# A change to a kernel

A Trainium2 kernel in Tile. Each change is traced through the code before it is run; then its result is given, and at the end why.

## The inputs

From the reference program:

~~~python
D_MODEL = 1024
BATCH = 1
SEQ = 512
DEPTH = 1
GRID_W = 64
CTX_LEN = 256
HEAD_DIM = 64
A_HEADS = 4
A_KV_HEADS = 2
A_WIDTH = A_HEADS * HEAD_DIM
A_KV_WIDTH = A_KV_HEADS * HEAD_DIM
HY_WIDTH = 256
HY_ORDER = 2
HY_IN = (HY_ORDER + 1) * HY_WIDTH
HY_BANDS = 16
HY_EMB_DIM = 1 + 2 * HY_BANDS
HY_HIDDEN = 64
HY_FILTER_CH = 2 * HY_ORDER * HY_WIDTH
HY_FAST_DECAY = 0.3
HY_SLOW_DECAY = 1.5
HY_TARGET = 1e-2
D_HEADS = 4
D_VALUE_DIM = 2 * HEAD_DIM
D_WIDTH = D_HEADS * D_VALUE_DIM
D_QK_WIDTH = D_HEADS * 2 * HEAD_DIM
MIX_WIDTH = A_WIDTH + HY_WIDTH + D_WIDTH
IN_SPLITS = (A_WIDTH, A_WIDTH + A_KV_WIDTH, A_WIDTH + 2 * A_KV_WIDTH, A_WIDTH + 2 * A_KV_WIDTH + HY_IN, A_WIDTH + 2 * A_KV_WIDTH + HY_IN + D_QK_WIDTH, A_WIDTH + 2 * A_KV_WIDTH + HY_IN + 2 * D_QK_WIDTH)
IN_WIDTH = A_WIDTH + 2 * A_KV_WIDTH + HY_IN + 2 * D_QK_WIDTH + D_WIDTH
D_FF = 2816
ROPE_THETA = 10000.0
Q_BLOCK = 128
EPS = 1e-6
kernel_name = 'hybrid_parallel_heads_flow_block'
~~~

The reference program's inputs, by name, type and shape:

~~~text
x: float32 [1, 512, 1024]
c: float32 [1, 1024]
ctx: float32 [1, 256, 1024]
c_ctx: float32 [1024]
norm1_g: float32 [1, 1024]
norm2_g: float32 [1, 1024]
w_mod: float32 [1, 1024, 6144]
b_mod: float32 [1, 6144]
w_in: float32 [1, 1024, 2816]
qn_a: float32 [1, 64]
kn_a: float32 [1, 64]
qn_d: float32 [1, 64]
kn_d: float32 [1, 64]
lam_q1: float32 [1, 64]
lam_k1: float32 [1, 64]
lam_q2: float32 [1, 64]
lam_k2: float32 [1, 64]
hy_conv_w: float32 [1, 3, 768]
hy_conv_b: float32 [1, 768]
hy_fw1: float32 [1, 33, 64]
hy_fb1: float32 [1, 64]
hy_fw2: float32 [1, 64, 64]
hy_fb2: float32 [1, 64]
hy_fw3: float32 [1, 64, 1024]
hy_fb3: float32 [1, 1024]
hy_freq: float32 [1, 64]
hy_bias: float32 [1, 2, 256]
g_out: float32 [1, 1024]
w_out: float32 [1, 1024, 1024]
w_up: float32 [1, 1024, 5632]
ffn_conv_w: float32 [1, 3, 2816]
ffn_conv_b: float32 [1, 2816]
w_down: float32 [1, 2816, 1024]
~~~

## The kernel

This version passes the check below. Parts that the changes do not touch are left out, as marked.

~~~python
import math
import numpy as np
import concourse.bass as bass
import concourse.tile as tile
from concourse import mybir
F32 = mybir.dt.float32
F32R = mybir.dt.float32r
AF = mybir.ActivationFunctionType
ALU = mybir.AluOpType
AX = mybir.AxisListType
PSUM = bass.MemoryType.PSUM
NOSYNC = mybir.DependencyInfo(mybir.DependencyClass.NoSync, mybir.DependencyReason.DATA)
P = 128
# ... lines 14 to 22 stand in the diff
D = 1024
T = 512
TC = 256
NK = D // P
# ... lines 27 to 33 left out
def block_kernel(tc, x, ctxt, small, ffs, wmod1, wmod2, whyd, wqkvd, woutd, wupd, wdownd,
                 fw1d, fw2d, fw3d, hbiasd, gains, identd, zTd, decayd, dftd, coefd, roped, out):
    nc = tc.nc
    V, S, G, T_ = nc.vector, nc.scalar, nc.gpsimd, nc.tensor
    dma = nc.sync.dma_start
    def pool(name, bufs=1, side="left", space=None):
# ... lines 40 to 49 left out
    def close(p):
        p_close.pop(id(p)).__exit__(None, None, None)
    def f(ap):
        return ap.bitcast(F32)
    def hi_of(dst, src, eng):
        if eng == "a":
            return S.copy(dst, src)
        elif eng == "v":
            V.tensor_copy(dst, src)
        else:
            G.tensor_scalar(dst, src, 1.0, 0.0, ALU.mult, ALU.add)
    def lo_of(dst, src, hi, eng):
        e = V if eng == "v" else G
        return e.tensor_tensor(dst, src, f(hi), ALU.subtract)
    def mm3(o, ah, al, bh, bl, start, stop):
        i0 = T_.matmul(o, ah, bh, start=start, stop=False)
        T_.matmul(o, ah, bl, start=False, stop=False)
        return i0, T_.matmul(o, al, bh, start=False, stop=stop)
    class Bank:
        def __init__(self, tile_):
            self.t, self.last = tile_, None
        def mm3(self, o, ah, al, bh, bl, stop):
            i0, i1 = mm3(o, ah, al, bh, bl, self.last is None, stop)
            if self.last is not None:
                tc.add_manual_dep(i0.ins, self.last.ins.name, NOSYNC, reason="order in the bank")
            self.last = i1
    cst = pool("cst")
    wp = pool("wp")
    tmp = pool("tmp")
    raw1 = pool("raw1")
    qk = pool("qk", side="right")
    dfp = pool("dfp", side="right")
    psB = pool("psB", space=PSUM)
    def pa(name):
        return psB.tile([P, 512], F32, tag="a", bufs=3, name=name)
# ... lines 85 to 91 stand in the diff
        def __init__(self, pl, units, heng, leng, rb=3, hb=2, tag="w", rpl=None):
            self.pl, self.units, self.heng, self.leng = pl, units, heng, leng
            self.rb, self.hb, self.tag = rb, hb, tag
            self.rpl, self.rtag = (rpl, "wr") if rpl is not None else (pl, tag + "r")
            self.raw, self.split = {}, {}
        def load(self, i):
            if i < len(self.units) and i not in self.raw:
                r = self.rpl.tile([P, 1024], F32, tag=self.rtag, bufs=self.rb, name=f"{self.tag}r{i}")
                dma(r, self.units[i])
                self.raw[i] = r
        def prep(self, i):
            if i < len(self.units) and i not in self.split:
                self.load(i)
                r = self.raw[i]
                h = self.pl.tile([P, 1024], F32R, tag=self.tag + "h", bufs=self.hb, name=f"{self.tag}h{i}")
                l = self.pl.tile([P, 1024], F32R, tag=self.tag + "l", bufs=self.hb, name=f"{self.tag}l{i}")
# ... lines 108 to 120 left out
    dma(smA, small)
    ident = cst.tile([P, P], F32, name="ident")
    dma(ident, identd)
    zT = fil1.tile([33, T], F32, name="zT")
    dma(zT, zTd)
    fw1 = fil1.tile([33, 64], F32, name="fw1")
    dma(fw1, fw1d)
    mraw = {}
    def mod1_load(*units):
        for i in units:
            mraw[i] = raw1.tile([P, 2048], F32, tag="r", bufs=4, name=f"mraw{i}")
            ins = dma(mraw[i], wmod1[i])
# ... lines 133 to 135 left out
    for h_ in range(2):
        dma(fw2[64 * h_:64 * h_ + 64], fw2d)
    fw3 = fil1.tile([65, 1024], F32, name="fw3")
    dma(fw3, fw3d)
# ... lines 140 to 143 left out
    dma(decay, decayd.rearrange("(a p) c -> p a c", p=P))
    mod1_load(1)
    hbias = fil.tile([1, 512], F32, name="hbias")
    dma(hbias, hbiasd)
    mod1_load(2)
    ones = cst.tile([P, P], F32, name="ones")
    V.memset(ones, 1.0)
    epsc = cst.tile([P, 1], F32, name="epsc")
    V.memset(epsc, EPS)
    mhalf = cst.tile([P, 64], F32, name="mhalf")
    V.memset(mhalf, -0.5)
    def rstd_of(o, ss, n, k):
        G.tensor_scalar(o, ss, 1.0 / n, EPS, ALU.mult, ALU.add)
        G.tensor_tensor(o, o, mhalf[:, :k], ALU.pow)
    cols = cst.tile([P, NCOL], F32, name="cols")
    t0 = pt("smAT")
    T_.transpose(t0[:, :NCOL], smA, ident[:NCOL, :NCOL])
    V.tensor_copy(cols, t0[:, :NCOL])
    sv = cst.tile([P, 16], F32, name="sv")
    S.activation(sv, cols[:, C_C:C_C + 16], AF.Silu)
    scol = fil.tile([P, 8, 32], F32, name="scol")
    G.memset(scol, 0.0)
# ... lines 166 to 173 left out
    def ftmp(name):
        return fil.tile([P, 512], F32, tag="tmp", bufs=8, name=name)
    def sin_layer(dst, ps, bcol, name):
        ar, kk = ftmp(name + "a")[:, :256], ftmp(name + "k")[:, :256]
        V.tensor_scalar(ar, ps, cols[:, bcol:bcol + 1], cols[:, C_FREQ:C_FREQ + 1], ALU.add, ALU.mult)
        V.tensor_scalar(kk, ar, 1.0 / TWO_PI, MAGIC, ALU.mult, ALU.add)
        V.tensor_scalar(kk, kk, -MAGIC, None, ALU.add)
        for cw in (CW1, CW2, CW3):
            V.scalar_tensor_tensor(ar, kk, -cw, ar, ALU.mult, ALU.add)
        ins = V.tensor_scalar(ar, ar, PI_LO, -PI_LO, ALU.min, ALU.max)
# ... lines 184 to 190 stand in the diff
    def mod1_columns():
        t0 = pt("modT")
        for i in range(4):
            T_.transpose(t0[:, i * P:(i + 1) * P], msb[:, i * P:(i + 1) * P], ident)
        return t0.rearrange("p (i j m) -> p i j m", i=4, j=4)[:, :, :, 0:2]
    dft = {}
    names = ("ce", "se", "co", "so", "ceT", "seT")
    def load_dft(g):
        if g < 2:
            stage = qk.tile([P, 4, 256], F32, tag=("yhn", "qa")[g], bufs=1, name=f"dft_{g}").rearrange("p a c -> p (a c)")
        else:
            stage = wp.tile([P, 1024], F32, tag="wr", bufs=3, name=f"dft_{g}")
        st = stage.rearrange("p (m a f) -> p m a f", m=2, a=2)
        dma(st, dftd[2 * g:2 * g + 2].rearrange("m (a p) f -> p m a f", p=P))
        h = dfp.tile([P, 2, 2, 256], F32R, name=f"dfh{g}")
        l = dfp.tile([P, 2, 2, 256], F32R, name=f"dfl{g}")
        hi_of(h, st, "a")
        lo_of(l, st, h, "p")
        for j in range(2):
            dft[names[2 * g + j]] = (h[:, j], l[:, j])
    ss = cst.tile([P, 6], F32, name="ss1")
    sx = cst.tile([P, 2, 6], F32, name="sx1")
    rs = cst.tile([P, 6], F32, name="rs1")
    xn = {}
    def x_load(a):
        xn[a] = big(f"xo{a}")
        dma(xn[a], x[a * P:(a + 1) * P, :] if a < 4 else ctxt[(a - 4) * P:(a - 3) * P, :])
    def normalise(a):
# ... lines 219 to 221 left out
        for j in range(2):
            junk = ftmp(f"xs{a}{j}") if a < 4 else hm_of(f"xs{a}{j}")
            S.activation(junk, xo[:, j * 512:(j + 1) * 512], AF.Square, accum_out=sx[:, j, a:a + 1])
        G.tensor_tensor(ss[:, a:a + 1], sx[:, 0, a:a + 1], sx[:, 1, a:a + 1], ALU.add)
        rstd_of(rs[:, a:a + 1], ss[:, a:a + 1], D, 1)
        G.tensor_scalar(xo, xo, rs[:, a:a + 1], 0.0, ALU.mult, ALU.add)
# ... lines 228 to 233 left out
    def fold_of(kind, i):
        src = sd[:, :, "sd".index(kind)]
        for nm, op, e in (("p", ALU.add, V), ("m", ALU.subtract, G if i else V)):
            o = ftmp(f"fp{kind}{nm}{i}")
            e.tensor_tensor(o, src[:, i], src[:, i + 2], op)
            h = fop.tile([P, 512], F32R, tag=f"fh{nm}{i}", bufs=1, name=f"fh{kind}{nm}{i}")
# ... lines 240 to 243 left out
    def transform(o, mat, m, src, parts=(1, 0)):
        mh, ml = dft[mat]
# ... lines 246 to 249 left out
    def spectrum(kind, mt, parts=(1, 0)):
# ... lines 251 to 259 left out
        if kind == "s":
# ... lines 261 to 263 left out
        for dst, cc, cs_ in todo:
            S.activation(dst, oc, AF.Copy, scale=coef[:, mt, cc:cc + 1])
            V.scalar_tensor_tensor(dst, os_, coef[:, mt, cs_:cs_ + 1], dst, ALU.mult, ALU.add)
    def transposed(grp, dh, dl, v, hm_tile):
        n = len(grp) * P
        for k in range(NK):
            t0 = pt(f"xT{v}{k}")
            for j, a in enumerate(grp):
                T_.transpose(t0[:, j * P:(j + 1) * P], xn[a][:, k * P:(k + 1) * P], ident)
            hm = hm_tile(f"hm{v}{k}")
            if k % 2:
                last[2] = V.tensor_scalar(hm[:, :n], t0[:, :n], gs1[:, v, k:k + 1], modc[:, k, v:v + 1], ALU.mult, ALU.add)
            else:
                S.activation(hm[:, :n], t0[:, :n], AF.Identity, scale=gs1[:, v, k:k + 1], bias=modc[:, k, v:v + 1])
            last[3] = hi_of(dh[:, k], hm[:, :n], "a")
            last[4 + k % 2] = lo_of(dl[:, k], hm[:, :n], dh[:, k], "p" if k % 2 else "v")
            yield
    order = tc.manual_schedule(engines={mybir.EngineType.PE})
    order.__enter__()
    lower, upper = slice(0, 64), slice(64, P)
    t0 = pa("f1")
    for h_, sl in ((0, lower), (1, upper)):
        T_.matmul(t0[sl, :256], fw1, zT[:, h_ * 256:(h_ + 1) * 256], start=True, stop=True)
# ... lines 287 to 289 left out
    h2 = fil1.tile([65, T], F32, name="h2")
    V.memset(h2[64:65], 1.0)
    t0 = pa("f2")
    for sl in (lower, upper):
        T_.matmul(t0[sl, :256], fw2[sl], h1[sl], start=True, stop=True)
# ... lines 295 to 300 left out
    dma(coef, coefd.rearrange("(m p) c -> p m c", p=P))
    mod1_load(4)
    for a in (2, 3):
        x_load(a)
    mod1_load(5)
    load_dft(1)
# ... lines 307 to 313 stand in the diff
            t0 = pa(f"f3_{a}{d}")
            T_.matmul(t0, h2[:, a * P:(a + 1) * P], fw3s[:, d], start=True, stop=True)
            V.tensor_tensor(sd[:, a, d].rearrange("p (o c) -> p o c", o=2), t0.rearrange("p (o c) -> p o c", o=2),
                            decay[:, a:a + 1, :].broadcast_to([P, 2, 256]), ALU.mult)
        habs = [ftmp(f"habs{a}{d}") for d in range(2)]
        for d in range(2):
            S.activation(habs[d], sd[:, a, d], AF.Abs)
# ... lines 321 to 323 left out
    def filter_norm(n):
        T_.matmul(l1, ones, hsum[aorder[n]], start=n == 0, stop=n == 3)
# ... lines 326 to 338 left out
    close(fil1)
# ... lines 340 to 344 left out
    V.scalar_tensor_tensor(hbias, l1[0:1], EPS, hbias, ALU.add, ALU.mult)
# ... lines 346 to 349 left out
    S.activation(nrm, l1, AF.Identity, bias=epsc)
# ... lines 351 to 361 left out
    S.copy(msb, mps)
# ... lines 363 to 366 left out
    modc = cst.tile([P, 16, 2], F32, name="modc")
# ... lines 368 to 394 left out
    yhn = qk.tile([P, 4, 256], F32, tag="yhn", bufs=1, name="yhn")
# ... lines 396 to 398 left out
    shy = Stream(wp, [whyd[i] for i in range(6)], lambda i: "a", lambda i: "v")
    with tc.issue_after(last[0].ins), tc.issue_after(loaded.ins):
        shy.get(0)
    for u in range(6):
# ... lines 403 to 410 left out
        ut = hyp.tile([P, T], F32, tag="ut", bufs=2, name=f"ut{u}")
        wc = lambda j: cols[:, C_HW + 6 * j + u:C_HW + 6 * j + u + 1]
        S.activation(ut, o, AF.Identity, bias=cols[:, C_HB + u:C_HB + u + 1], scale=wc(1))
        V.scalar_tensor_tensor(ut[:, 1:], o[:, :-1], wc(0), ut[:, 1:], ALU.mult, ALU.add)
        V.scalar_tensor_tensor(ut[:, :-1], o[:, 1:], wc(2), ut[:, :-1], ALU.mult, ALU.add)
        fo = hyp.tile([P, T], F32, tag="fo", bufs=1, name=f"ufo{u}")
# ... lines 417 to 423 left out
        t0 = pt(f"hyT{u}")
        for j in range(4):
            T_.transpose(t0[:, j * P:(j + 1) * P], fo[:, j * P:(j + 1) * P], ident)
# ... lines 427 to 434 left out
    with tc.issue_after(hT_end[0].ins), tc.issue_after(hT_end[1].ins):
        for a in (4, 5):
            normalise(a)
    for _ in transposed((4, 5), cTh, cTl, 1, hm_of):
# ... lines 439 to 445 stand in the diff
            cm, co_, sm, so_ = (("ce", 0, "se", 2), ("co", 2, "so", 0))[par]
            transform(vv[:, :256], cm, m, lambda i: (pmh[:, co_ + i], pml[:, co_ + i]))
            transform(vv[:, 256:], sm, m, lambda i: (pmh[:, so_ + i], pml[:, so_ + i]))
            v2 = vv.rearrange("p (w c) -> p w c", w=2)
            a1 = A14[:, 0:2, oc] if mt == 0 else A14[:, mt + 1:mt + 2, oc].broadcast_to([P, 2, 256])
            t1 = hyp.tile([P, 2, 256], F32, tag="t1", bufs=2, name=f"t1{order}{mt}")
            t2 = hyp.tile([P, 2, 256], F32, tag="t2", bufs=2, name=f"t2{order}{mt}")
# ... lines 453 to 456 left out
            yh_ = hyp.tile([P, 2, 256], F32R, tag="yh", bufs=2, name=f"yh{order}{mt}")
            yl_ = hyp.tile([P, 2, 256], F32R, tag="yl", bufs=2, name=f"yl{order}{mt}")
            hi_of(yh_, t1, "a")
            lo_of(yl_, t1, yh_, "p")
            for w_, (dst, mat) in enumerate((("P", "ceT"), ("M", "seT")) if par == 0 else (("M", "coT"), ("P", "soT"))):
                mh, ml = dft[mat]
                for tt in range(2):
                    sl = slice(tt * P, (tt + 1) * P)
                    PM[dst].mm3(PM[dst].t[:, tt * 256:(tt + 1) * 256], mh[:, m, sl], ml[:, m, sl],
                                yh_[:, w_], yl_[:, w_], mt == 3 and tt == 1)
        ms = hyp.tile([P, 512], F32, tag="t1", bufs=2, name=f"ms{order}")
        S.copy(ms, PM["M"].t)
        r = yhn if order else xg[0]
        fl = lambda t, a: t[:, a:a + 2].rearrange("p a c -> p (a c)")
        for a, op, e in ((0, ALU.add, V), (2, ALU.subtract, G)):
            t = hyp.tile([P, 512], F32, tag="t2", bufs=2, name=f"pm{order}{a}")
            V.tensor_tensor(t, PM["P"].t, ms, op)
            e.tensor_tensor(fl(r, a), t, fl(xg[order], a), ALU.mult)
# ... lines 475 to 485 left out
    ssh = cst.tile([P, 4], F32, name="ssh")
    for a in range(4):
        t = hyp.tile([P, 512], F32, tag="t1", bufs=2, name=f"yhsq{a}")
        S.activation(t[:, :256], yhn[:, a], AF.Square, accum_out=ssh[:, a:a + 1])
    rsh = cst.tile([P, 4], F32, name="rsh")
    rstd_of(rsh, ssh, 256, 4)
    for a in range(4):
        G.tensor_scalar(yhn[:, a], yhn[:, a], rsh[:, a:a + 1], 0.0, ALU.mult, ALU.add)
    close(hyp)
    close(dfp)
    yp = pool("yp", side="right")
    wx = pool("wx", side="right")
    vy = pool("vy", side="right")
    qd = qk.tile([P, 4, 512], F32, tag="qd", bufs=1, name="qd")
    qa = qk.tile([P, 4, 256], F32, tag="qa", bufs=1, name="qa")
    kd = [vy.tile([P, 6, 256], F32, tag=f"kd{i}", bufs=1, name=f"kd{i}") for i in range(2)]
    ka = vy.tile([P, 6, P], F32, name="ka")
    gbc = tmp.tile([P, 4, 64], F32, name="gbc")
    for i in range(4):
        dma(gbc[:, i, :], gains[i:i + 1, :].broadcast_to([P, 64]))
    rope = tmp.tile([P, 2, 4, 64], F32, name="rope")
    dma(rope, roped.rearrange("s (a p) d -> p s a d", p=P))
    def tables(i):
        a = tmp.tile([P, 4, 64], F32, tag="cg", bufs=2, name=f"cg{i}")
        b = tmp.tile([P, 4, 64], F32, tag="sg", bufs=2, name=f"sg{i}")
        gb = gbc[:, i:i + 1, :].broadcast_to([P, 4, 64])
        with tc.issue_after(hT_end[1].ins):
            G.tensor_tensor(a, rope[:, 0], gb, ALU.mult)
            G.tensor_tensor(b, rope[:, 1], gb, ALU.mult)
        return a, b
    def y_tile(name):
# ... lines 517 to 531 stand in the diff
        lo_of(ql, t0, qh, "v")
        dma(f(qs[0:64, 0]), f(qh[0:64]))
        dma(f(qs[64:P, 0]), f(ql[0:64]))
        dma(f(qs[0:64, 1]), f(ql[64:P]))
# ... lines 536 to 564 stand in the diff
            for j in range(2):
                hr = slice(64 * j, 64 * j + 64)
# ... lines 567 to 587 stand in the diff
    lp = cst.tile([P, 4], F32, name="lp")
    V.tensor_tensor(lp[:, 0:1], cols[:, C_LAM:C_LAM + 1], cols[:, C_LAM + 1:C_LAM + 2], ALU.mult)
    V.tensor_tensor(lp[:, 1:2], cols[:, C_LAM + 2:C_LAM + 3], cols[:, C_LAM + 3:C_LAM + 4], ALU.mult)
    t0 = pt("lamps")
    T_.matmul(t0[:, :2], ones, lp[:, 0:2], start=True, stop=True)
    V.tensor_copy(lp[:, 0:2], t0[:, :2])
    V.memset(lp[:, 2:4], math.e)
    G.tensor_tensor(lp[:, 0:2], lp[:, 2:4], lp[:, 0:2], ALU.pow)
    V.tensor_tensor(nlam, lp[:, 1:2], lp[:, 0:1], ALU.subtract)
    V.tensor_scalar(nlam, nlam, -LAM_INIT, None, ALU.add)
    Vt = []
    m2 = pool("m2", side="right")
# ... lines 600 to 605 stand in the diff
        if n == m2s["end"]:
            return
        m2s["n"] = n + 1
        g, k = n // NK, n % NK
        r = m2s["pl"].tile([P, D], F32, tag="mr", bufs=2, name=f"mraw{g}{k}")
        dma(r, wmod2[g, k])
        if k == 0:
            m2s["a"] = m2s["pl"].tile([P, D], F32, tag="ma", bufs=1, name=f"macc{g}")
            V.tensor_scalar(m2s["a"], r, sv[:, 0:1], None, ALU.mult)
        else:
            V.scalar_tensor_tensor(m2s["a"], r, sv[:, k:k + 1], m2s["a"], ALU.mult, ALU.add)
        if k == NK - 1:
            def due(a=m2s["a"]):
                t0 = m2s["ps"](f"mc{g}")
# ... lines 620 to 626 stand in the diff
    corder = (0, 1, 4, 2, 3, 5, 6, 7)
    tabs = {}
    for ci, ch in enumerate(corder):
        kv = ch in (2, 3, 5, 6, 7)
# ... lines 631 to 641 stand in the diff
                th, tl = (hTh, hTl) if b < 2 else (cTh, cTl)
                for j in range(2):
                    tt = (2 * b + j) if b < 2 else j
                    sl = slice(tt * P, (tt + 1) * P)
                    for kk in range(4):
# ... lines 647 to 652 stand in the diff
            kt0 = 2 + 2 * b if lat else 0
            bv = bank.rearrange("p (j g d) -> p j g d", j=2, g=4)
            b2 = bank.rearrange("p (j c) -> p j c", j=2)
            if ch in (0, 1, 2, 3, 4, 5):
# ... lines 657 to 663 left out
                t512 = lambda nm: big(f"{nm}{ch}{b}")[:, :2 * ngr * 64].rearrange("p (j g d) -> p j g d", j=2, g=ngr)
                sq = t512("sq")
                S.activation(sq, src, AF.Square)
                s8 = tmp.tile([P, 2, ngr], F32, tag="s8", bufs=2, name=f"s8{ch}{b}")
                V.tensor_reduce(s8, sq, AX.X, ALU.add)
                r8 = tmp.tile([P, 2, ngr], F32, tag="r8", bufs=2, name=f"r8{ch}{b}")
                rstd_of(r8.rearrange("p j g -> p (j g)"), s8.rearrange("p j g -> p (j g)"), 64, 2 * ngr)
                if isq:
                    G.tensor_scalar(r8, r8, QK_SCALE, 0.0, ALU.mult, ALU.add)
                if isq:
                    dst = (qa[:, 2 * b:2 * b + 2, :] if ch == 4 else qd[:, 2 * b:2 * b + 2, ch * 256:(ch + 1) * 256])
                elif ch == 5:
                    dst = ka[:, kt0:kt0 + 2, :]
                else:
                    dst = kd[ch - 2][:, kt0:kt0 + 2, :]
                dst4 = dst.rearrange("p j (g d) -> p j g d", d=64)
                r4 = r8.rearrange("p j g -> p j g").unsqueeze(3).broadcast_to([P, 2, ngr, 64])
                if lat:
                    ra, rb = t512("ra"), t512("rb")
                    for tg, tab in zip((ra, rb), tabs[ti]):
                        tb = tab[:, 2 * b:2 * b + 2, :].unsqueeze(2).broadcast_to([P, 2, ngr, 64])
                        V.tensor_tensor(tg, src, tb, ALU.mult)
                    swp = rb.rearrange("p j g (i w) -> p (j g i) w", w=2)[:, :, ::-1]
                    ras = ra.rearrange("p j g (i w) -> p (j g i) w", w=2)
                    G.tensor_tensor(ras, ras, swp, ALU.add)
                    G.tensor_tensor(dst4, ra, r4, ALU.mult)
                else:
# ... lines 691 to 693 left out
                    G.tensor_tensor(dst4, ra, r4, ALU.mult)
            if ch == 5:
                if b == 0:
                    for i in range(2):
                        t = vy.tile([P, 6, P], F32, name=f"va{i}")
                        G.memset(t, 0.0)
                        Vt.append(t)
                for i in range(2):
                    cs = slice(128 + 64 * i, 192 + 64 * i)
                    S.copy(Vt[i][:, kt0:kt0 + 2, 64 * i:64 * i + 64], b2[:, :, cs])
            if ch >= 6:
                if b == 0:
                    Vt += [vy.tile([P, 6, P], F32, tag=f"vd{ch}{i}", bufs=1, name=f"vd{ch}{i}") for i in range(2)]
                for i in range(2):
# ... lines 708 to 716 stand in the diff
    close(tmp)
    psC = pool("psC", space=PSUM)
    att = pool("att")
    def ps_y(name):
        return psC.tile([P, 512], F32, tag="y", bufs=1, name=name)
    def ps_t(name):
# ... lines 723 to 741 stand in the diff
            t = vy.tile([P, 2, 6, P], F32R, tag=f"kd{j}", bufs=1, name=f"vas{j}")
            hi_of(t[:, 0], Vt[j], "a")
            yield
            lo_of(t[:, 1], Vt[j], t[:, 0], "p")
            va_split.append(t)
            yield
    def at_tiles(m, kind, name):
        at = att.tile([P, 6, 256], F32R if kind == "a" else F32, tag="at", bufs=3, name="at" + name)
        if kind == "d":
            return at, None
        return at, [vy.tile([P, 3, 256], F32R, tag=f"vd{6 + m % 2}{i}", bufs=1, name=f"al{i}{name}") for i in range(2)]
    def natural(name, ysb):
        t0 = ps_t("yn" + name)
        for tt in range(4):
            T_.transpose(t0[:, tt * P:(tt + 1) * P], ysb[:, tt * P:(tt + 1) * P], ident)
        return t0
    def y3(name):
        return att.tile([P, 512], F32, tag="y3", bufs=3, name=name)
    Y = [None] * 8
    def y_out(slot, name, yn, rev=False):
        t0 = ps_t("yT" + name)
        for tt in range(4):
            T_.transpose(t0[:, tt * P:(tt + 1) * P], yn(tt), ident)
        yt = y_tile(f"Y{slot}")
# ... lines 766 to 769 left out
        for sl, h, l in parts:
            S.activation(h, t0[:, sl], AF.Copy, scale=gc)
        yield
# ... lines 773 to 775 left out
        yield
    def finish_d(h, yps, rr):
        ysb = y3(f"ysbd{h}")
        S.copy(ysb, yps)
        yield
        yn0 = natural(f"d{h}", ysb)
        yn, sq = y3(f"ynd{h}"), y3(f"ysqd{h}")
        S.copy(yn, yn0)
        S.activation(sq, yn, AF.Square)
        yield
        v4 = lambda t: t.rearrange("p (a d) -> p a d", a=4)
        s4 = att.tile([P, 3, 4], F32, tag="s4", bufs=2, name=f"s4d{h}")
        V.tensor_reduce(s4[:, 0], v4(sq), AX.X, ALU.add)
        V.tensor_tensor(s4[:, 1], rr[:, :, 0], rr[:, :, 0], ALU.mult)
        V.tensor_tensor(s4[:, 0], s4[:, 0], s4[:, 1], ALU.mult)
        rstd_of(s4[:, 2], s4[:, 0], P, 4)
        yield
        yield
        V.scalar_tensor_tensor(s4[:, 2], s4[:, 2], 1.0 - LAM_INIT, rr[:, :, 0], ALU.mult, ALU.mult)
        V.tensor_tensor(v4(yn), v4(yn), s4[:, 2].unsqueeze(2).broadcast_to([P, 4, P]), ALU.mult)
        yield
        yield from y_out(4 + h, f"d{h}", lambda tt: yn[:, tt * P:(tt + 1) * P])
    sta = att.tile([P, 4, 4], F32, name="sta")
    rra = att.tile([P, 4, 4], F32, name="rra")
    sa = att.tile([P, 3, 4], F32, name="sa")
    yna = {}
    def finish_a(b, yps):
        V.reciprocal(rra[:, :, 2 * b:2 * b + 2], sta[:, :, 2 * b:2 * b + 2])
        ysb = y3(f"ysba{b}")
        S.copy(ysb, yps)
        yield
        yn0 = natural(f"a{b}", ysb)
        yield
        yn = att.tile([P, 4, 2, 64], F32, name=f"yna{b}")
        V.tensor_tensor(yn, yn0.rearrange("p (a j d) -> p a j d", a=4, j=2),
                        rra[:, :, 2 * b:2 * b + 2].unsqueeze(3).broadcast_to([P, 4, 2, 64]), ALU.mult)
        yield
        sq = y3(f"ysqa{b}").rearrange("p (a c) -> p a c", a=4)
        S.activation(sq, yn.rearrange("p a j d -> p a (j d)"), AF.Square)
        yield
        V.tensor_reduce(sa[:, b], sq, AX.X, ALU.add)
        yna[b] = yn
        if b == 1:
            V.tensor_tensor(sa[:, 0], sa[:, 0], sa[:, 1], ALU.add)
            rstd_of(sa[:, 2], sa[:, 0], 256, 4)
            yield
            yield
            for b_ in range(2):
                yv = yna[b_].rearrange("p a j d -> p a (j d)")
                V.tensor_tensor(yv, yv, sa[:, 2].unsqueeze(2).broadcast_to([P, 4, P]), ALU.mult)
                yield
                yield from y_out(b_, f"a{b_}", lambda tt: yv[:, tt])
    steps = []
    for i, (kind, h) in enumerate(jobs):
        if kind == "d":
# ... lines 831 to 837 stand in the diff
        nm = f"{kind}{h}{tt}{j}{jj}"
# ... lines 839 to 863 stand in the diff
        if tt % 2 == 0 and hh == 0:
            state["at", n // 2] = at_tiles(n // 2, kind, nm)
        at, al = state["at", n // 2]
        sl = slice((tt % 2) * P, (tt % 2 + 1) * P)
        t0 = ps_t("T" + nm)
        for i in range(3):
            T_.transpose(t0[:, i * P:(i + 1) * P], p_[:, (3 * hh + i) * P:(3 * hh + i + 1) * P], ident)
# ... lines 871 to 873 left out
        if al:
            later.append(lambda: lo_of(al[hh][:, :, sl], tv, hi, "v"))
    def values(n):
        i, kind, h, tt, j = steps[n]
        hf_ = tt // 2
        at, al = state["at", n // 2]
        if ("y", i) not in state:
            state["y", i] = ps_y(f"y{kind}{h}")
        yps = state["y", i]
        o = yps[:, hf_ * 256:(hf_ + 1) * 256]
        for kt in range(3 * (tt % 2), 3 * (tt % 2) + 3):
            if kind == "d":
                T_.matmul(o, Vt[2 + h][:, kt], at[:, kt], start=kt == 0, stop=kt == 5)
            else:
                v = va_split[j]
# ... lines 889 to 895 stand in the diff
    def start(g):
        running.append(g)
    def advance():
        for g in list(running):
            try:
                next(g)
            except StopIteration:
                running.remove(g)
    wo = {}
    po = {}
    korder = (4, 5, 6, 7, 2, 3, 0, 1)
    def wo_unit(n_):
# ... lines 908 to 920 stand in the diff
    def po_of(tt, n):
        if (tt, n) not in po:
            if n:
                po[tt, n] = (ps_y, ps_t, ps_s, ps_y)[tt](f"o{tt}{n}")[:, :512]
            else:
                o = ps_s(f"o{tt}{n}")
                po[tt, n], po[tt + 1, n] = o[:, :512], o[:, 512:]
        return po[tt, n]
    def accumulate(tt, n, i0, i1):
        sl = slice(tt * P, (tt + 1) * P)
        for i in range(i0, i1):
# ... lines 932 to 939 stand in the diff
    order.__enter__()
    while n < len(steps) + D_V:
# ... lines 942 to 948 stand in the diff
            b = HY_AT.index(n)
            start(y_out(2 + b, f"h{b}", lambda tt, b=b: yhn[:, tt, b * P:(b + 1) * P], rev=True))
        late = n >= LATE
        if late:
            if on(D_T):
                for hh in range(2):
                    transposes(n - D_T, held[n - D_T][0], hh)
                held.pop(n - D_T)
            if n - 1 in waiting:
                held[n - 1] = waiting.pop(n - 1)()
            if on(D_C):
                combine(n - D_C, held[n - D_C])
            while later:
                later.pop(0)()
# ... lines 963 to 967 left out
        else:
            held[n] = front(n, 0)()
            if on(D_C):
                combine(n - D_C, held[n - D_C])
            advance()
            if on(D_T):
                transposes(n - D_T, held[n - D_T][0], 0)
            held[n] += front(n, 1)()
            if on(D_T):
                transposes(n - D_T, held.pop(n - D_T)[0], 1)
# ... lines 978 to 983 left out
        for tt, i in fill[:cnt]:
# ... lines 985 to 987 left out
    while running:
        advance()
    for tt, i in fill:
        accumulate(tt, 0, i, i + 1)
    order.__exit__(None, None, None)
# ... lines 993 to 998 stand in the diff
    up_ = pool("up")
    dp = pool("dp")
    x1 = x1p.tile([P, 4, D], F32, name="x1")
    h2h = h2p.tile([P, NK, T], F32R, name="h2h")
    h2l = h2p.tile([P, NK, T], F32R, name="h2l")
    for n_ in range(3, 8):
        wo_unit(n_)
    for tt in range(4):
        dma(x1[:, tt], x[tt * P:(tt + 1) * P, :])
    mrow = x1p.tile([P, D], F32, name="mrow")
    def spread(i, pst):
        for n in range(2):
            t0 = pst(f"mr{i}{n}")
            for k in range(4):
                src = mcol[:, 3 * i, 4 * n + k:4 * n + k + 1].broadcast_to([P, P])
                T_.transpose(t0[:, k * P:(k + 1) * P], src, ident)
            S.copy(mrow[:, n * 512:(n + 1) * 512], t0)
    spread(0, ps_t)
    ss2 = cst.tile([P, 3, 4], F32, name="ss2")
    rs2 = cst.tile([P, 4], F32, name="rs2")
    xn2 = {}
    def project(tt, n):
        o, ns = po_of(tt, n), slice(n * 512, (n + 1) * 512)
        t = dp.tile([P, 512], F32, tag="ot", bufs=2, name=f"ot{tt}{n}")
        V.tensor_tensor(t, o, mrow[:, ns], ALU.mult)
        V.tensor_tensor(x1[:, tt, ns], x1[:, tt, ns], t, ALU.add)
        S.activation(t, x1[:, tt, ns], AF.Square, accum_out=ss2[:, n, tt:tt + 1])
        if n:
            V.tensor_tensor(ss2[:, 2, tt:tt + 1], ss2[:, 0, tt:tt + 1], ss2[:, 1, tt:tt + 1], ALU.add)
            rstd_of(rs2[:, tt:tt + 1], ss2[:, 2, tt:tt + 1], D, 1)
    def normalise(pair):
        for tt in (2 * pair, 2 * pair + 1):
            xo = dp.tile([P, D], F32, tag="xo2", bufs=2, name=f"xo2{tt}")
            S.activation(xo[:, :512], x1[:, tt, :512], AF.Copy, scale=rs2[:, tt:tt + 1])
            V.tensor_scalar(xo[:, 512:], x1[:, tt, 512:], rs2[:, tt:tt + 1], None, ALU.mult)
            xn2[tt] = xo
    def modulate2(pair, k):
        hs = slice(pair * 256, pair * 256 + 256)
        t0 = ps_t(f"xT2{pair}{k}")[:, :256]
        for j in range(2):
            T_.transpose(t0[:, j * P:(j + 1) * P], xn2[2 * pair + j][:, k * P:(k + 1) * P], ident)
        hm = dp.tile([P, 256], F32, tag="hm2", bufs=2, name=f"hm2{pair}{k}")
# ... lines 1041 to 1044 left out
    su = Stream(up_, [wupd[i] for i in range(2 * NFF)], lambda i: "a", lambda i: "p" if i < 4 else "v", rb=3, hb=HB, tag="u", rpl=wp)
# ... lines 1046 to 1050 left out
    def up(i, w_, o, sl, ks=range(NK)):
# ... lines 1052 to 1054 left out
    order = tc.manual_schedule(engines={E_.PE})
    order.__enter__()
    for tt in range(0, 4, 2):
# ... lines 1058 to 1061 left out
    for tt in range(3):
# ... lines 1063 to 1074 left out
    for pair in range(2):
        hs = slice(pair * 256, pair * 256 + 256)
        k3 = 0
        for k in range(NK):
            while k2 < min(k + UP_AHEAD, NK):
                modulate2(pair, k2)
                k2 += 1
            for i in range(2):
                ks = (k,) if i == 0 or k > UP_LAG else () if k < UP_LAG else range(UP_LAG + 1)
                for w_ in range(2):
                    up(i, w_, halves[i][w_], hs, ks)
# ... lines 1086 to 1091 left out
    order.__exit__(None, None, None)
    close(dp)
    close(wx)
    close(yp)
    close(qk)
    ep = pool("ep")
    smB = ep.tile([88, P], F32, name="smB")
    dma(smB, ffs)
    fcol = ep.tile([P, 88], F32, name="fcol")
    gT = ep.tile([P, NFF, T], F32, name="gT")
    t0 = ps_y("smBT")
    T_.transpose(t0[:, :88], smB, ident[:88, :88])
# ... lines 1104 to 1110 stand in the diff
        oa, ov = halves[i] if i < 2 else pair_of(i)
        if i >= 2:
            for w_, o in enumerate((oa, ov)):
                up(i, w_, o, slice(0, T))
        wc = lambda j: fcol[:, 22 * j + i:22 * j + i + 1]
        t = ep.tile([P, T], F32, tag="ga", bufs=2, name=f"ga{i}")
        S.activation(t, oa, AF.Identity, bias=wc(3), scale=wc(1))
        V.scalar_tensor_tensor(t[:, 1:], oa[:, :-1], wc(0), t[:, 1:], ALU.mult, ALU.add)
        V.scalar_tensor_tensor(t[:, :-1], oa[:, 1:], wc(2), t[:, :-1], ALU.mult, ALU.add)
        ge = ep.tile([P, T], F32, tag="ge", bufs=2, name=f"ge{i}")
        S.activation(ge, t, AF.Gelu_apprx_tanh)
        V.tensor_tensor(gT[:, i], ge, ov, ALU.mult)
    close(psC)
# ... lines 1124 to 1126 left out
    sd = Stream(up_, [wdownd[i] for i in range(NFF)], lambda i: "a", lambda i: "v", rb=3, hb=HB, tag="u", rpl=wp)
    gs = {}
    def gsplit(k):
        if k not in gs:
            gh = ep.tile([P, T], F32R, tag="gh", bufs=HB, name=f"gh{k}")
            gl = ep.tile([P, T], F32R, tag="gl", bufs=HB, name=f"gl{k}")
# ... lines 1133 to 1149 left out
        for tt in range(4):
# ... lines 1151 to 1155 left out
    for tt in range(4):
# ... lines 1157 to 1207 left out
def _constants():
    f4 = np.float32
    n = 512
    order = np.concatenate([np.arange(256), np.arange(511, 255, -1)])
# ... lines 1212 to 1221 left out
    tt = (2 * np.arange(256) + 1)[:, None].astype(np.float64)
# ... lines 1223 to 1225 left out
    ce, se, co, so = np.cos(ae), np.sin(ae), np.cos(ao), np.sin(ao)
# ... lines 1227 to 1238 left out
    ident = np.eye(128, dtype=f4)
    return [np.ascontiguousarray(a.astype(f4)) for a in (ident, zT, decay, dft, coef, rope)]
def kernel(**inputs):
# ... lines 1242 to 1245 left out
    for n, a in enumerate(_lay_out(inputs)):
        arrays[f"in{n}_dram"] = a
        args.append(nc.dram_tensor(f"in{n}_dram", a.shape, F32, kind="ExternalInput").ap())
# ... lines 1249 to 1253 left out
~~~

## The check

Each version is built for the chip and then run in the instruction-level simulator with its race detector on. The run must end, and the outputs must be finite and agree with the reference within bounds. A version can fail by a data race, a semaphore race, a deadlock, NaN or inf, wrong values, a read of memory that it has not written, or a refusal by the build. The simulator fills memory that was never written with NaN and refuses most reads of bytes that still belong to an earlier tile. Tile gives a tile its slot at its first write; tiles of one tag take their slots in the order in which the code first writes them, while other ready work may be reordered; a deadlock over slots is found when the kernel is built.

## Change 1, to the kernel above

~~~diff
--- before.py
+++ after.py
@@ -14,9 +14,10 @@
 WO_LO = "ppppvvvv"
 D_C, D_T, D_V = 1, 3, 5
 LATE = 16
-PREP_AT = (0, 4, 7, 12, 17)
+EARLY = 3
+PREP_AT = (4, 7, 12, 17)
 VA_AT = 13
-HY_AT = (2, 3)
+HY_AT = (5, 6)
 WO_AT = (24, 26, 28)
 TAIL = (2, 0, 0, 0, 0, 0, 7, 0, 0, 2)
 UP_AT, UP_AHEAD, UP_NEXT, UP_LAG = 4, 5, 5, 2
@@ -85,7 +86,7 @@
     def pt(name):
         return psB.tile([P, 512], F32, tag="t", bufs=3, name=name)
     def pp(name):
-        return psB.tile([P, 512], F32, tag="p", bufs=2, name=name)
+        return psB.tile([P, 1024], F32, tag="p", bufs=1, name=name)
     def big(name):
         return tmp.tile([P, 1024], F32, tag="b", bufs=4, name=name)
     class Stream:
@@ -184,7 +185,8 @@
         for o, i in dst:
             S.activation(o, ar[i], AF.Sin)
         return ins
-    mps = pp("modc")
+    modl = pp("modl")
+    mps, l1 = modl[:, :512], modl[:, 512:]
     def mod1(k):
         for j in range(4):
             T_.matmul(mps[32 * j:32 * j + 32], scol[:, k], mraw[k][:, j * 512:(j + 1) * 512], start=k == 0, stop=k == 7)
@@ -307,7 +309,6 @@
     mod1_load(6)
     loaded = mod1_load(7)
     sd = fil.tile([P, 4, 2, 512], F32, name="sd")
-    l1 = pp("l1")
     hsum = {}
     def filter_part(a):
         for d in range(2):
@@ -439,7 +440,8 @@
         pass
     def conv(order, pmh, pml):
         oc = slice(order * 256, (order + 1) * 256)
-        PM = {"P": Bank(pp(f"P{order}")), "M": Bank(pp(f"M{order}"))}
+        pm = pp(f"PM{order}")
+        PM = {"P": Bank(pm[:, :512]), "M": Bank(pm[:, 512:])}
         for mt in range(4):
             par, m = mt // 2, mt % 2
             vv = pt(f"vv{order}{mt}")
@@ -517,15 +519,40 @@
         return yp.tile([P, 2, T], F32R, tag="y", bufs=8, name=name)
     def rows_of(t, n):
         return t.rearrange("p a c -> p (a c)")[:, :n]
-    def stack_q(name, tiles, ps, early, res):
+    jobs = [("d", h) for h in range(4)] + [("a", b) for b in range(2)]
+    prepared = [{} for _ in jobs]
+    sets = {}
+    def set_of(i):
+        w = i % 2
+        if w not in sets:
+            if w:
+                q = m2.tile([P, 1024], F32R, tag="ma", bufs=1, name="qsX")
+                k = wx.tile([P, 2, 1024], F32R, tag="x", bufs=1, name="ksX")
+                z = [m2.tile([P, 1024], F32R, tag="mr", bufs=2, name=f"kzX{j}")[:, :768] for j in range(2)]
+                q, k = q.rearrange("p (a c) -> p a c", a=2), [k[:, j, :768] for j in range(2)]
+            else:
+                q = att.tile([P, 2, T], F32R, name="qsY")
+                k = att.tile([P, 2, 768], F32R, name="ksY")
+                z = att.tile([P, 2, 768], F32R, name="kzY")
+                k, z = [k[:, j] for j in range(2)], [z[:, j] for j in range(2)]
+            for j in range(2):
+                G.memset(f(z[j][64 - 64 * j:128 - 64 * j]), 0.0)
+            sets[w] = q, k, z
+        return sets[w]
+    def unstacked(i, name):
+        if i == 1:
+            return tmp.tile([P, 1024], F32R, tag="b", bufs=4, name=name)
+        return att.tile([P, 1024], F32R, tag="qk", bufs=1, name=name)
+    def stack_q(i, name, tiles, ps):
+        res = prepared[i]
         t0 = ps("qT" + name)
         for tt in range(4):
             T_.transpose(t0[:, tt * P:(tt + 1) * P], tiles(tt), ident)
-        if early:
-            qhl, qs = y_tile("qhl" + name), y_tile("qs" + name)
-        else:
-            qhl = att.tile([P, 2, T], F32R, tag="qk", bufs=1, name="qhl" + name)
-            qs = att.tile([P, 2, T], F32R, tag="qs", bufs=2, name="qs" + name)
+        if i == 0:
+            qhl, res["kh"], qs = (y_tile(n + name) for n in ("qhl", "kh", "qs"))
+        else:
+            qhl = unstacked(i, "qhl" + name).rearrange("p (a c) -> p a c", a=2)
+            qs = set_of(i)[0]
         qh, ql = qhl[:, 0], qhl[:, 1]
         hi_of(qh, t0, "a")
         yield
@@ -536,29 +563,21 @@
         dma(f(qs[64:P, 1]), f(qh[64:P]))
         res["q"] = qs
         yield
-    kzs = []
-    def stack_k(name, tiles, ps, early, res):
-        if early:
-            kh, *ks, kz0, kz1 = (rows_of(y_tile(f"{n}{name}"), 768) for n in ("kh", "ks0", "ks1", "kz0", "kz1"))
+    def stack_k(i, name, tiles, ps):
+        res = prepared[i]
+        if i == 0:
+            kh = rows_of(res.pop("kh"), 768)
+            *ks, kz0, kz1 = (rows_of(y_tile(f"{n}{name}"), 768) for n in ("ks0", "ks1", "kz0", "kz1"))
             kz = [kz0, kz1]
             for j in range(2):
                 G.memset(f(kz[j][64 - 64 * j:128 - 64 * j]), 0.0)
         else:
-            kh = att.tile([P, 768], F32R, tag="qk", bufs=1, name="kh" + name)
-            ks = att.tile([P, 2, 768], F32R, tag="ks", bufs=2, name="ks" + name)
-            ks = [ks[:, 0], ks[:, 1]]
-            if len(kzs) < 2:
-                kz = att.tile([P, 2, 768], F32R, name="kz" + name)
-                for j in range(2):
-                    G.memset(f(kz[64 - 64 * j:128 - 64 * j, j]), 0.0)
-                kzs.append([kz[:, 0], kz[:, 1]])
-            else:
-                kzs.append(kzs[-2])
-            kz = kzs[-1]
+            kh = unstacked(i, "kh" + name)[:, :768]
+            _, ks, kz = set_of(i)
         for half in range(2):
             t0 = ps(f"kT{half}" + name)
-            for i in range(3):
-                T_.transpose(t0[:, i * P:(i + 1) * P], tiles(3 * half + i), ident)
+            for n in range(3):
+                T_.transpose(t0[:, n * P:(n + 1) * P], tiles(3 * half + n), ident)
             sl = slice(half * 384, half * 384 + 384)
             hi_of(kh[:, sl], t0[:, :384], "a")
             yield
@@ -567,21 +586,19 @@
                 lo_of(kz[j][hr, sl], t0[hr, :384], kh[hr, sl], "v")
             if half:
                 for j in range(2):
-                    for half in range(2):
-                        dma(f(ks[j][64 * half:64 * half + 64]), f(kh[64 * j:64 * j + 64]))
+                    for hf_ in range(2):
+                        dma(f(ks[j][64 * hf_:64 * hf_ + 64]), f(kh[64 * j:64 * j + 64]))
                 res["k"] = ks, kz
             yield
-    jobs = [("d", h) for h in range(4)] + [("a", b) for b in range(2)]
-    prepared = [{} for _ in jobs]
-    def prepare(i, ps, early=False):
+    def prepare(i, ps):
         kind, h = jobs[i]
         if kind == "d":
-            yield from stack_q(f"d{h}", lambda tt: qd[:, tt, h * P:(h + 1) * P], ps, early, prepared[i])
-            yield from stack_k(f"d{h}", lambda kt: kd[h // 2][:, kt, (h % 2) * P:(h % 2 + 1) * P], ps, early, prepared[i])
-        else:
-            yield from stack_q(f"a{h}", lambda tt: qa[:, tt, h * P:(h + 1) * P], ps, early, prepared[i])
+            yield from stack_q(i, f"d{h}", lambda tt: qd[:, tt, h * P:(h + 1) * P], ps)
+            yield from stack_k(i, f"d{h}", lambda kt: kd[h // 2][:, kt, (h % 2) * P:(h % 2 + 1) * P], ps)
+        else:
+            yield from stack_q(i, f"a{h}", lambda tt: qa[:, tt, h * P:(h + 1) * P], ps)
             if h == 0:
-                yield from stack_k("a", lambda kt: ka[:, kt], ps, early, prepared[i])
+                yield from stack_k(i, "a", lambda kt: ka[:, kt], ps)
             else:
                 prepared[i]["k"] = prepared[i - 1]["k"]
     nlam = cst.tile([P, 1], F32, name="nlam")
@@ -600,6 +617,8 @@
     mcol = cst.tile([P, 4, 8], F32, name="mcol")
     m2s = {"n": 0, "pl": m2, "end": 3 * NK}
     def mod2_step():
+        if m2s.pop("pause", False):
+            return
         if "due" in m2s:
             m2s.pop("due")()
         n = m2s["n"]
@@ -620,7 +639,40 @@
                 for i in range(NK):
                     T_.matmul(t0[:, 2 * i:2 * i + 2], a[:, i * P:(i + 1) * P], ones[:, 0:2], start=True, stop=True)
                 V.tensor_tensor(mcol[:, g], t0[:, 0:16:2], cols[:, C_BM + 8 * g:C_BM + 8 * g + 8], ALU.add)
-            m2s["due"] = due
+            m2s["due"], m2s["pause"] = due, True
+    def scores(s, qs, ks, kz, j, tt):
+        q2 = qs[:, j, tt * P:(tt + 1) * P]
+        for c0, c1 in ((0, 512), (512, 768)):
+            T_.matmul(s[:, c0:c1], q2, ks[j][:, c0:c1], start=True, stop=False)
+            T_.matmul(s[:, c0:c1], q2, kz[j][:, c0:c1], start=False, stop=True)
+    def exp_of(p_, mx, s, stat):
+        V.tensor_reduce(mx, s[:, :768], AX.X, ALU.max, negate=True)
+        S.activation(p_, s[:, :768], AF.Exp, bias=mx, scale=1.0, accum_out=stat)
+    def mix(pj, rr, st, ml):
+        V.reciprocal(rr, st)
+        V.scalar_tensor_tensor(ml, rr[:, 1:2], nlam, st[:, 0:1], ALU.mult, ALU.mult)
+        G.tensor_scalar(pj[1], pj[1], ml, 0.0, ALU.mult, ALU.add)
+        G.tensor_tensor(pj[0], pj[0], pj[1], ALU.add)
+    held = {}
+    state = {"st0": cst.tile([P, 4, 2], F32, name="std0"), "rr0": cst.tile([P, 4, 2], F32, name="rrd0")}
+    def early_step(e):
+        n, jj = divmod(e, 2)
+        if n >= EARLY:
+            return
+        qs, (ks, kz) = prepared[0]["q"], prepared[0]["k"]
+        s = pp(f"se{n}{jj}")
+        scores(s, qs, ks, kz, jj, n)
+        if jj:
+            p_ = big(f"pe{n}{jj}")[:, :768]
+        else:
+            p_ = f(rows_of(y_tile(f"pe{n}{jj}"), 768))
+            held[n] = []
+        mx = cst.tile([P, 1], F32, tag="mxe", bufs=2, name=f"mxe{n}{jj}")
+        exp_of(p_, mx, s, state["st0"][:, n, jj:jj + 1])
+        held[n].append(p_)
+        if jj:
+            ml = cst.tile([P, 1], F32, tag="mle", bufs=2, name=f"mle{n}")
+            mix(held[n], state["rr0"][:, n], state["st0"][:, n], ml)
     m2s["ps"] = pt
     corder0 = (0, 1, 4, 2, 3, 5, 6, 7)
     squ = Stream(wp, [wqkvd[2 * c_ + u] for c_ in corder0 for u in range(2)], lambda i: "a", lambda i: "v")
@@ -631,11 +683,15 @@
         banks = [pa(f"q{ch}L0"), pa(f"q{ch}L1")] + ([pa(f"q{ch}C")] if kv else [])
         banks = [Bank(t) for t in banks]
         if ci == 6:
-            for _ in prepare(0, pt, True):
+            for _ in prepare(0, pt):
                 pass
         for u in range(2):
-            for _ in range(2 if 2 * ci + u > 2 else 0):
+            for _ in range(0 if 2 * ci + u < 3 else 2 if ci < 3 else 3):
                 mod2_step()
+            if ci == 7 and u == 0:
+                while m2s["n"] < m2s["end"] or "due" in m2s:
+                    mod2_step()
+                nextp = prepare(1, pt)
             wh, wl = squ.get(2 * ci + u)
             wh, wl = (w.rearrange("p (k c) -> p k c", k=4) for w in (wh, wl))
             for b, bank in enumerate(banks):
@@ -647,6 +703,9 @@
                         k = 4 * u + kk
                         bank.mm3(bank.t[:, j * 256:(j + 1) * 256], th[:, k, sl], tl[:, k, sl], wh[:, kk], wl[:, kk],
                                  j == 1 and k == NK - 1)
+                if ci == 7:
+                    early_step(3 * u + b)
+                    next(nextp, None)
         for b, bank in enumerate(banks):
             bank = bank.t
             lat = b < 2
@@ -708,9 +767,8 @@
                     t = Vt[2 + 2 * (ch - 6) + i]
                     cs = slice(i * P, (i + 1) * P)
                     hi_of(t[:, kt0:kt0 + 2, :], b2[:, :, cs], "v" if i else "a")
-    while m2s["n"] < m2s["end"] or "due" in m2s:
-        mod2_step()
-    close(m2)
+    for _ in nextp:
+        pass
     close(psB)
     close(cTp)
     close(hTp)
@@ -723,19 +781,6 @@
         return psC.tile([P, 512], F32, tag="t", bufs=3, name=name)
     def ps_s(name):
         return psC.tile([P, 1024], F32, tag="s", bufs=2, name=name)
-    def scores(name, qs, ks, kz, j, tt):
-        s = ps_s("s" + name)
-        q2 = qs[:, j, tt * P:(tt + 1) * P]
-        for c0, c1 in ((0, 512), (512, 768)):
-            T_.matmul(s[:, c0:c1], q2, ks[j][:, c0:c1], start=True, stop=False)
-            T_.matmul(s[:, c0:c1], q2, kz[j][:, c0:c1], start=False, stop=True)
-        return s
-    def exp_of(name, s, stat):
-        mx = att.tile([P, 1], F32, tag="mx", bufs=4, name="mx" + name)
-        V.tensor_reduce(mx, s[:, :768], AX.X, ALU.max, negate=True)
-        p_ = att.tile([P, 768], F32, tag="p", bufs=7, name="p" + name)
-        S.activation(p_, s[:, :768], AF.Exp, bias=mx, scale=1.0, accum_out=stat)
-        return p_
     va_split = []
     def split_va():
         for j in range(2):
@@ -831,7 +876,6 @@
             steps += [(i, kind, h, tt, None) for tt in range(4)]
         else:
             steps += [(i, kind, h, 2 * hf_ + c, j) for hf_ in range(2) for j in range(2) for c in range(2)]
-    state = {}
     def front(n, jj):
         i, kind, h, tt, j = steps[n]
         qs, (ks, kz) = prepared[i]["q"], prepared[i]["k"]
@@ -839,25 +883,26 @@
         if kind == "a":
             if jj:
                 return lambda: []
-            s = scores(nm, qs, ks, kz, j, tt)
-            return lambda: [exp_of(nm, s, sta[:, tt, 2 * h + j:2 * h + j + 1])]
-        if tt == 0 and jj == 0:
-            state["st", i] = att.tile([P, 4, 2], F32, tag="st", bufs=2, name=f"std{h}")
-            state["rr", i] = att.tile([P, 4, 2], F32, tag="rr", bufs=3, name=f"rrd{h}")
-        st = state["st", i]
-        s = scores(nm, qs, ks, kz, jj, tt)
-        return lambda: [exp_of(nm, s, st[:, tt, jj:jj + 1])]
+            stat, j_ = sta[:, tt, 2 * h + j:2 * h + j + 1], j
+        else:
+            if f"st{i}" not in state:
+                state[f"st{i}"] = att.tile([P, 4, 2], F32, tag="st", bufs=2, name=f"std{h}")
+                state[f"rr{i}"] = att.tile([P, 4, 2], F32, tag="rr", bufs=3, name=f"rrd{h}")
+            stat, j_ = state[f"st{i}"][:, tt, jj:jj + 1], jj
+        s = ps_s("s" + nm)
+        scores(s, qs, ks, kz, j_, tt)
+        def rest():
+            mx = att.tile([P, 1], F32, tag="mx", bufs=4, name="mx" + nm)
+            p_ = att.tile([P, 768], F32, tag="p", bufs=7, name="p" + nm)
+            exp_of(p_, mx, s, stat)
+            return [p_]
+        return rest
     def combine(n, pj):
         i, kind, h, tt, j = steps[n]
-        if kind == "a":
+        if kind == "a" or n < EARLY:
             return
-        nm = f"{kind}{h}{tt}"
-        st, rr = state["st", i], state["rr", i]
-        V.reciprocal(rr[:, tt], st[:, tt])
-        ml = att.tile([P, 1], F32, tag="ml", bufs=4, name=f"ml{nm}")
-        V.scalar_tensor_tensor(ml, rr[:, tt, 1:2], nlam, st[:, tt, 0:1], ALU.mult, ALU.mult)
-        G.tensor_scalar(pj[1], pj[1], ml, 0.0, ALU.mult, ALU.add)
-        G.tensor_tensor(pj[0], pj[0], pj[1], ALU.add)
+        ml = att.tile([P, 1], F32, tag="ml", bufs=4, name=f"ml{kind}{h}{tt}")
+        mix(pj, state[f"rr{i}"][:, tt], state[f"st{i}"][:, tt], ml)
     def transposes(n, p_, hh):
         i, kind, h, tt, j = steps[n]
         nm = f"{kind}{h}{tt}{j}{hh}"
@@ -889,7 +934,7 @@
                 state["last"] = mm3(o, v[:, 0, kt], v[:, 1, kt], at[:, kt], al[kt // 3][:, kt % 3],
                                     j == 0 and kt == 0, j == 1 and kt == 5)[1]
         if tt % 2 and hf_ == 1 and j != 0:
-            start(finish_d(h, yps, state["rr", i]) if kind == "d" else finish_a(h, yps))
+            start(finish_d(h, yps, state[f"rr{i}"]) if kind == "d" else finish_a(h, yps))
     running = []
     later = []
     waiting = {}
@@ -908,13 +953,12 @@
         r = wp.tile([P, D], F32, tag="wr", bufs=3, name=f"or{n_}")
         dma(r, woutd[n_])
         if n_ in (2, 7):
-            pl, tg, bf = wx, "x", 1
-        elif n_ in (3, 4):
-            pl, tg, bf = dp, "o", 2
-        else:
-            pl, tg, bf = wp, "w", 2
-        h = pl.tile([P, D], F32R, tag=tg + "h", bufs=bf, name=f"oh{n_}")
-        l = pl.tile([P, D], F32R, tag=tg + "l", bufs=bf, name=f"ol{n_}")
+            h = wx.tile([P, 2, D], F32R, tag="x", bufs=1, name=f"ox{n_}")
+            h, l = h[:, 0], h[:, 1]
+        else:
+            pl, tg = (dp, "o") if n_ in (3, 4) else (wp, "w")
+            h = pl.tile([P, D], F32R, tag=tg + "h", bufs=2, name=f"oh{n_}")
+            l = pl.tile([P, D], F32R, tag=tg + "l", bufs=2, name=f"ol{n_}")
         hi_of(h, r, "a")
         lo_of(l, r, h, WO_LO[n_])
         wo[n_] = h.rearrange("p (k c) -> p k c", k=2), l.rearrange("p (k c) -> p k c", k=2)
@@ -932,8 +976,7 @@
             wh, wl = wo[4 * n + i // 2]
             y = Y[korder[i]]
             mm3(po_of(tt, n), y[:, 0, sl], y[:, 1, sl], wh[:, i % 2], wl[:, i % 2], i == 0, i == 7)
-    held = {}
-    n = 0
+    n = EARLY
     on = lambda d: 0 <= n - d < len(steps)
     E_ = mybir.EngineType
     order = tc.manual_schedule(engines={E_.PE, E_.DVE, E_.Activation})
@@ -942,7 +985,7 @@
         if n in WO_AT:
             wo_unit(WO_AT.index(n))
         if n in PREP_AT:
-            start(prepare(PREP_AT.index(n) + 1, ps_t))
+            start(prepare(PREP_AT.index(n) + 2, ps_t))
         if n == VA_AT:
             start(split_va())
         if n in HY_AT:
@@ -993,6 +1036,7 @@
     gs2 = cst.tile([P, 8], F32, name="gs2")
     V.scalar_tensor_tensor(gs2, mcol[:, 2], 1.0, cols[:, C_N2:C_N2 + 8], ALU.add, ALU.mult)
     close(att)
+    close(m2)
     close(vy)
     x1p = pool("x1p")
     h2p = pool("h2p")
@@ -1104,7 +1148,7 @@
     V.tensor_copy(fcol, t0[:, :88])
     m2s["pl"], m2s["ps"], m2s["end"] = ep, ps_y, 4 * NK
     for i in range(NFF):
-        if 2 <= i < 20 and i % 2 == 0:
+        if 2 <= i <= 20 and i % 2 == 0:
             mod2_step()
         if i == 20:
             spread(1, ps_y)
~~~

### Trace

1. Diff inventory.
 - Constants: `EARLY = 3`, `PREP_AT` loses its 0, `HY_AT` becomes (5, 6).
 - `pp`: one [P, 1024] PSUM tile with `bufs=1`; `mps` and `l1` become halves of `modl`; `PM` P and M become halves of one tile.
 - `set_of`, `unstacked`, `stack_q`, `stack_k`: operand sets in `m2` tags "ma"/"mr", `wx` tag "x", `att`, and `tmp` tag "b".
 - `mod2_step`: a "pause" key. `scores`, `exp_of` and `mix` move ahead; `early_step` is new, with `cst` tiles.
 - Chunk loop: more `mod2_step` calls, a drain, `nextp`. `m2` closes after `att`.
 - `front`/`combine`: `state` keys renamed. `wo_unit`: one [P, 2, D] tile in "x". The loop starts at n=3. The feed-forward loop calls `mod2_step` at i=20 too.

2. PSUM. `psB` holds a: 3 banks, t: 3 banks, p: 4096 B = 2 banks, 8 in all. `modl[:, :512]` is exactly one 2 KiB bank and `modl[:, 512:]` the next. Can `l1`'s start clear `mps`' written-bits? The Trainium skill's PSUM page limits the clear to the bank that holds the output, so no. `PM` splits on the same bank edge, and `Bank` starts each half once. Conv order 1 needs the tile back from order 0; its last readers are `S.copy(ms, PM["M"].t)` and the V ops on `PM["P"].t`, all earlier in code. Other callers of `pp` may stand in lines left out.

3. `mod2_step` counts. One group takes eight loads, then a pause, then a call that runs `due` and begins the next group, so three groups take 24 + 3 pauses + 1 = 28 calls. Scheduled calls: 3·2 for ci 1 (u=1) and ci 2, 8·3 for ci 3 to 6, 3 at ci 7 u 0, which is 33. Can the drain loop spin? With n=24 and "due" set, one call pops the pause, the next pops `due`, and it ends. In the feed-forward part, i=2..16 give eight loads, 18 the pause, 20 `due`, and only then `spread(1, ps_y)` reads `mcol`. The added `<= 20` is exactly what is needed.

4. Set X from `m2`. `qsX` takes "ma" (`bufs=1`, 4096 B), whose previous holder `macc2` has its last read in `due`. The drain stands before `nextp = prepare(1, pt)` is first advanced, so the slot can be released. `kzX0` and `kzX1` take both "mr" slots after the last raw read. Each z gets its zero half from `G.memset` and its other half from `lo_of(kz[j][hr, sl], ...)` for both halves of 384, so all 768 columns are written. `ksX` is filled by DMAs on both 64-row halves. All four quarter blocks of `qs` are written too.

5. The generator of job 1 has six yields: q hi, q DMA, then hi and lo for each half of k. `next(nextp, None)` runs at 2·3 = 6 places in ci 7, and the remainder is drained before `close(psB)` and `close(tmp)`. It reads `qd` columns 128:256 and `kd[0]`, produced by chunks 0 and 2, which are done.

6. `early_step(3 * u + b)`: e=0 gives n=0, jj=0; e=3 gives n=1, jj=1; e=5 gives n=2, jj=1. Chunk 7 has three banks, so all six come. `prepared[0]` was filled at ci 6. `nlam` is finished before the chunk loop. Six `se` tiles share one slot; each is freed by its own reduce and exp, which depend on no later PE work.

7. Does anything in `tmp` outlive its pool? `pe{n}1` sits in "b" and is last read by `mix`'s `G.tensor_tensor(pj[0], pj[0], pj[1], ALU.add)`. Later transposes read only `held[..][0]`, which is in `yp`. The "b" sequence is qhl, pe01, kh, pe11, pe21: five tiles on four slots, and qhl's last reads are q DMAs already emitted.

8. `yp` tag "y", 8 slots. Job 0 takes seven: qhl, kh, qs, ks0, ks1, kz0, kz1. `pe00` takes the eighth. `pe10` and `pe20` need two back; qhl and kh are dead after the stacking DMAs, while the other five live until step 3. 5 + 3 = 8, an exact fit. Could `pe20` be made to wait for qs? By first write qs precedes kh (and the kz memsets do as well), so strict rotation in that order would block on a reader later in PE order. Slots drawn from a free pool find kh's slot, and calls made in the order qhl, kh, qs would suit rotation by call. No printed line shows a strict first-write rotation. This remains the tightest point.

9. The main loop at n=3. `front(3)` finds `st0` and `rr0` in `state`. `combine(2)` returns on `n < EARLY`; `transposes(0, held[0][0], 0)` finds its entry and makes the `at` tile, because tt=0 and hh=0. At n=4, `combine(3)` does its own mix. `values(0)` comes at n=5. At n=5, `y_out` for the first hyena block wants a y slot: the operands of job 0 were last read at n=3 and `pe00` at n=3. That closes.

10. Overwriting the shared sets. Job 3 (i=3) starts at n=7, while job 1 scores at 4..7. The first advance at n=7 writes only `qk`-tag data before `front(7, 1)`; the qs DMA is in the next segment. Job 4 starts at 12, after job 2's 8..11; job 5 takes only `qsX` at 17, after job 3's 12..15. Its k comes from `prepared[4]`, set Y. Reads of the old values are thus emitted before the writes, and Tile orders the WAR pair. The starts for i=2..5 keep their old numbers; additional advances lie in lines left out.

11. `wo_unit(2)` at n=28 wants "x": `ksX` was last read at n=15. Unit 7 follows after `fill` used unit 2. Both are 8192 B, as xh + xl was.

12. Space while `att` is open: `att` loses 4096 (qs) + 6144 (ks) + 6144 (kz) = 16384 B; `m2` retained adds 12288 B. The net is smaller. `cst` grows by some tens of bytes plus padding; the total cannot be formed. Right-side order vy, m2 is kept by `close(m2)` before `close(vy)`. `hTp` and `cTp` close under a live `m2`, as they already did under live `vy`, so they cannot lie below it on that side.

13. Operand rules: GpSimd touches only SBUF here; reduce and exp read two banks of one `pp` tile as they did with `ps_s`. `p_` from a y tile is viewed by `f(...)` as F32, which matches the transposes.

14. Weighing: no certain fault appears. The riskiest new access is `pe20` in the full "y" tag, closed by the earlier DMA reads of kh, `dma(f(ks[j][64 * hf_:...]), f(kh[...]))`, which free a slot. Should it fail, a slot deadlock at build is likeliest. The forecast is a pass.

Verdict before the run: it passes the check (chance of passing: 77 in 100).

### Result

The version passed the check.

## Why change 1 passed

A near version produced NaN or inf:

~~~text
NonfiniteError: mr10_6236 has 65536 nan elements, 100%
~~~

From that version to this one:

~~~diff
--- before.py
+++ after.py
@@ -1149,5 +1149,5 @@
     m2s["pl"], m2s["ps"], m2s["end"] = ep, ps_y, 4 * NK
     for i in range(NFF):
-        if 2 <= i < 20 and i % 2 == 0:
+        if 2 <= i <= 20 and i % 2 == 0:
             mod2_step()
         if i == 20:
~~~

The easiest place to break was the feed-forward loop. The change makes `mod2_step` set `m2s["due"], m2s["pause"] = due, True`, so after each group of eight loads one call returns at `if m2s.pop("pause", False)`, and only the call after it runs `due`.

With n at 24 and the end at 32, the calls at i = 2, 4, ..., 16 make the eight loads of group 3. The call at 18 spends the pause. The call at 20, which `if 2 <= i <= 20` admits, runs `due`, the writer of `mcol[:, 3]`. It stands just before `spread(1, ps_y)`, which transposes `mcol[:, 3 * i, ...]` with i = 1.

The near version has `i < 20`: nine calls, so `due` has not run when `spread` reads. Its message fits: `mr10` is the name of `spread(1, ...)`'s first tile, and 65536 elements is 128 × 512, all NaN, since the simulator fills unwritten memory with NaN.

The rule, every byte written before its first read, comes from the check's description; the call count comes from the code. Without the pause, nine calls were enough: eight loads, then `due` at 18.

On a chip. No chip run of this version is shown, and a pass in the simulator leaves that open.

The trace in hindsight. The forecast was right. Step 3 decided it: eight loads at 2 to 16, pause at 18, `due` at 20, then `spread(1, ps_y)`. Its other counts hold on recount: 24 + 3 + 1 = 28 calls needed, 6 + 24 + 3 = 33 made before the drain. Step 14 ranked `pe20` in the full "y" tag as the riskiest access instead of this one.

Step 8 left open whether slots rotate strictly by first write and leaned on a guess about a free pool; the result shows that this build found no deadlock there, not which slot policy holds. Steps 2, 10 and 12 rested partly on left-out lines (other `pp` callers, extra advances, the full space total); the build and run show no fault there.

To carry over. When a change adds an idle call to a step function that also runs a deferred write, recount the calls at every site that drives it, and check that the deferred write comes before its first reader.
